# A change to a kernel

A Trainium2 kernel in raw Bass. Each change is traced through the code before it is run; then its result is given, and at the end why.

## The inputs

From the reference program:

~~~python
D_MODEL = 1024
BATCH = 1
SEQ = 256
DEPTH = 1
N_MIXERS = 2
RMS_EPS = 1e-5
SSD_EXPAND = 2
SSD_D_INNER = SSD_EXPAND * D_MODEL
SSD_HEADDIM = 64
SSD_N_HEADS = SSD_D_INNER // SSD_HEADDIM
SSD_N_GROUPS = 4
SSD_HEADS_PER_GROUP = SSD_N_HEADS // SSD_N_GROUPS
SSD_D_STATE = 128
SSD_D_CONV = 4
SSD_CHUNK = 128
SSD_GN = SSD_N_GROUPS * SSD_D_STATE
SSD_CONV_DIM = SSD_D_INNER + 2 * SSD_GN
SSD_IN_DIM = SSD_D_INNER + SSD_CONV_DIM + SSD_N_HEADS
DA_HEAD_DIM = 64
DA_N_HEADS = D_MODEL // (2 * DA_HEAD_DIM)
DA_Q_BLOCK = 128
MEM_LEN = 256
XA_N_HEADS = 4
XA_HEAD_DIM = D_MODEL // XA_N_HEADS
N_EXPERTS = 32
TOP_K = 4
D_FF = D_MODEL
SWIGLU_LIMIT = 7.0
SWIGLU_ALPHA = 1.702
MOE_BLOCK = 256
N_SSD_LAYERS = (DEPTH + N_MIXERS - 1) // N_MIXERS
N_DA_LAYERS = DEPTH // N_MIXERS
kernel_name = 'hybrid_ssd_diffattn_memxattn_moe'
~~~

The reference program's inputs, by name, type and shape:

~~~text
x: float32 [1, 256, 1024]
mem: float32 [1, 256, 1024]
mixer_norm: float32 [1, 1024]
xattn_norm: float32 [1, 1024]
mem_norm: float32 [1, 1024]
ffn_norm: float32 [1, 1024]
ssd_w_in: float32 [1, 1024, 5152]
ssd_conv_w: float32 [1, 4, 3072]
ssd_conv_b: float32 [1, 3072]
ssd_dt_bias: float32 [1, 32]
ssd_a_log: float32 [1, 32]
ssd_d: float32 [1, 32]
ssd_norm: float32 [1, 2048]
ssd_w_out: float32 [1, 2048, 1024]
da_w_qkv: float32 [0, 1024, 3072]
da_lambda_q1: float32 [0, 64]
da_lambda_k1: float32 [0, 64]
da_lambda_q2: float32 [0, 64]
da_lambda_k2: float32 [0, 64]
da_subln: float32 [0, 128]
da_w_o: float32 [0, 1024, 1024]
xa_w_q: float32 [1, 1024, 1024]
xa_w_kv: float32 [1, 1024, 2048]
xa_w_o: float32 [1, 1024, 1024]
moe_w_router: float32 [1, 1024, 32]
moe_b_router: float32 [1, 32]
moe_w_gate_up: float32 [1, 32, 1024, 2048]
moe_b_gate_up: float32 [1, 32, 2048]
moe_w_down: float32 [1, 32, 1024, 1024]
moe_b_down: float32 [1, 32, 1024]
final_norm: float32 [1024]
~~~

## The kernel

This version passes the check below. Parts that the changes do not touch are left out, as marked.

~~~python
from contextlib import ExitStack
import concourse.bass as bass
from concourse import mybir
F32 = mybir.dt.float32
F32R = mybir.dt.float32r
I32 = mybir.dt.int32
U32 = mybir.dt.uint32
ALU = mybir.AluOpType
ACT = mybir.ActivationFunctionType
AX_X = mybir.AxisListType.X
ds = bass.ds
P = 128
SEQ = 256
TC = SEQ // P
D = 1024
# ... lines 16 to 21 left out
NE, TOPK = 32, 4
SLOTS = 64
CHUNKS = SEQ // SLOTS
NCOL = NE * CHUNKS
DUMMY = NCOL
PAIRS = NE // 2
MAX_EXTRA = TOPK * SEQ // (SLOTS + 1)
# ... lines 29 to 31 left out
WP = 4096
EP = 2048
GP, DP = 4, 2
GR = 4
GJ = 2 * GP // GR
# ... lines 37 to 42 stand in the diff
          d_skip, ssd_norm, w_out, xa_w_q, xa_w_kv, xa_w_o, w_router, b_router, w_gate_up, b_gate_up,
          w_down, b_down, final_norm, out):
    with ExitStack() as ctx:
        def sb(name, shape, dt=F32):
            return ctx.enter_context(nc.sbuf_tensor(name, shape, dt))
        def sem(name):
            return ctx.enter_context(nc.semaphore(name))
# ... lines 50 to 58 left out
        def part(base, first, end, r=None, **sizes):
            v = base[:, first:end]
            return v.rearrange(r, **sizes) if r else v
# ... lines 62 to 66 left out
        odd_ring = nc.alloc_sbuf_tensor_at("odd_ring", [P, GP * WP], F32, offset=wring_at + 8 * WP)
# ... lines 68 to 102 left out
        g_ffn = part(sq, 0, D)
# ... lines 104 to 113 left out
        scatT = part(wring, 6144, 6400)
# ... lines 115 to 117 left out
        xn = part(wring, 0, 2048, r="p (t n) -> p t n", t=TC)
        gus = part(wring, 2048, 3072)
        gu = part(wring, 3072, 4096, r="p (a j h s) -> p a j h s", a=2, j=4, h=2)
        yg = part(wring, 2048, 4096, r="p (t n) -> p t n", t=TC)
        ysb = sb("ysb", [P, 512])
        state = ysb
        cst = sb("cst", [P, 4, P])
# ... lines 125 to 130 stand in the diff
        wrt = sb("wrt", [P, KD, NE])
        parT = sb("parT", [P, 168])
        convw_c, convb_c, g_mix, g_xa, g_mem, g_ssd, g_rt = 0, 96, 120, 128, 136, 144, 160
        bguT = sb("bguT", [P, NE * 16])
# ... lines 135 to 138 left out
        nrm = sb("nrm", [P, 6, 2])
        rst = sb("rst", [P, 6, 2])
# ... lines 141 to 152 left out
        mask4 = sb("mask4", [P, TC, NCOL])
        gate = sb("gate", [P, TC, NE])
# ... lines 155 to 158 left out
        nacx = mask4
# ... lines 160 to 164 left out
        col = sb("col", [P, 3])
        cnt = sb("cnt", [P, 3])
        pick = sb("pick", [P, 16])
        lst = sb("lst", [1, 48])
        lst_i = sb("lst_i", [1, 48], I32)
        ps_all = ctx.enter_context(nc.psum_tensor("ps", [P, 8 * 512], F32))
        ps = [ps_all[:, 512 * b:512 * (b + 1)] for b in range(8)]
        sums = ps_all[:, 4 * 512:8 * 512].rearrange("p (t n c) -> p t n c", n=2, t=TC)
        ld_x = [sem(f"ld_x{t}") for t in range(TC)]
        (ld_mem, ld_rows, ld_small, ld_bg, ld_g, ld_bdn, ld_wdt, ld_wrt, cst_step, cst_done) = (
            sem(n) for n in ("ld_mem", "ld_rows", "ld_small", "ld_bg", "ld_g", "ld_bdn", "ld_wdt",
                             "ld_wrt", "cst_step", "cst_done"))
        w_first = sem("w_first")
        w_ready = [sem(f"w_ready{s}") for s in range(3)]
        g_ready = [sem(f"g_ready{s}") for s in range(2 * GP)]
        d_ready = [sem(f"d_ready{s}") for s in range(DP)]
        dl_ready = [sem(f"dl_ready{s}") for s in range(4 * DP)]
        (par_ps, par_sb, std, normed, nt_ps, nt_dve, nt_act, dt_ps, dt_e, dt_s, da_ok, ac_ps,
         u_ps, conv_done, silu_done, z_ps, z_done, xs_ps, xs_done, bt_ps, bt_sb, dec_in, dec_ok) = (
            sem(n) for n in ("par_ps", "par_sb", "std", "normed", "nt_ps", "nt_dve",
# ... lines 185 to 187 left out
        acx_ok, rall_ok, l_ok = sem("acx_ok"), sem("rall_ok"), sem("l_ok")
        (prep_ps, cb_ok, exp_ok, mt_ok, main_ps, st_ok, xde_ok, y_read, u_ok, ssu_ok, kv_ps,
         kv_sb, stdu, un_ok, ut_ps, ut_hi, ut_lo, wo_ps, h_ok) = (
            sem(n) for n in ("prep_ps", "cb_ok", "exp_ok", "mt_ok", "main_ps", "st_ok",
                             "xde_ok", "y_read", "u_ok", "ssu_ok", "kv_ps", "kv_sb", "stdu", "un_ok", "ut_ps",
                             "ut_hi", "ut_lo", "wo_ps", "h_ok"))
        (q_ps, q_sb, sc_ps, nmax, pexp, pn_ok, pT_ps, pT_sb, pv_ps, pv_sb) = (
            sem(n) for n in ("q_ps", "q_sb", "sc_ps", "nmax", "pexp", "pn_ok", "pT_ps", "pT_sb", "pv_ps",
                             "pv_sb"))
        (rt_ps, lmax, rexp, mask_ok, gate_ok, rank_ps, cnt_ps, val_ok, pos_ps, pick_ok, lst_ps, lst_ok) = (
            sem(n) for n in ("rt_ps", "lmax", "rexp", "mask_ok", "gate_ok", "rank_ps", "cnt_ps", "val_ok",
                             "pos_ps", "pick_ok", "lst_ps", "lst_ok"))
        ld_gf, wh_ok, wl_ok, xz_hi, oh_ok = (
            sem(n) for n in ("ld_gf", "wh_ok", "wl_ok", "xz_hi", "oh_ok"))
        tap_ok = sem("tap_ok")
        dtT_ps, dtT_sb = sem("dtT_ps"), sem("dtT_sb")
        wo_half, gu_part = sem("wo_half"), sem("gu_part")
        hT_ps, hT_act, hT_dve, wrt_ok, lgT_ok, lg_ps, mask4_ok, first_ps, lim_ok = (
# ... lines 206 to 211 stand in the diff
        (hot_ok, gath_a, gath_b, xsa_ok, xsb_ok, gu_used, gus_act, gus_dve, t_ps, gate_b, up_b, sg_ok, act_ok, dn_used, y_ok,
         scat_ok, st_ps, sT_ok, fin_ps, stdf, o_ok, ld_out) = (
            sem(n) for n in ("hot_ok", "gath_a", "gath_b", "xsa_ok", "xsb_ok", "gu_used", "gus_act", "gus_dve", "t_ps", "gate_b",
                             "up_b", "sg_ok", "act_ok", "dn_used", "y_ok", "scat_ok", "st_ps", "sT_ok", "fin_ps",
# ... lines 216 to 269 left out
        def u_out(p, b, m):
            return ps[(0, 1, 6, 7)[2 * b + m]][:, 0:SEQ] if p == 0 else ps[2 * (p % 2) + b][:, SEQ * m:SEQ * (m + 1)]
# ... lines 272 to 275 left out
        def gu_slot(n):
            if n < GP:
                return slot(n)
            return part(odd_ring, WP * (n - GP), WP * (n - GP + 1))
        def gu_w(n):
            return gu_slot(n).rearrange("p (k n) -> p k n", k=2)
        def dn_w(s):
            return slot(GP + s).rearrange("p (k n) -> p k n", k=4)
        def dn_last(n):
            return gu_slot(n).rearrange("p (k n) -> p k n", k=4)
        def gu_group(odd, j):
            base = part(odd_ring, 0, GP * WP) if odd else part(ring, 0, GP * WP)
            return base[:, GS * WP * j:GS * WP * (j + 1)].rearrange("p (k n) -> p k n", k=GR)
        gu_rows = w_gate_up.rearrange("e (j p k) n -> e j p k n", p=P, k=GR)
        def gu_dram(e, s, k0, k1):
            return gu_rows[e, s // GS, :, 2 * (s % GS) + k0:2 * (s % GS) + k1, :]
        dn_dram = w_down.rearrange("e (s p k) n -> e s p k n", p=P, k=4)
        def load_gate_up(sp, e, odd, s):
            n = GP * odd + s
            sp.dma_start(gu_w(n), gu_dram(e, s, 0, 2)).then_inc(g_ready[n], 16)
        def load_down(sp, e, s):
            sp.dma_start(dn_w(s), dn_dram[e, s, :, :, :]).then_inc(d_ready[s], 16)
        def load_gate_up_row(sp, e, odd, s, kk):
            n = GP * odd + s
            sp.dma_start(gu_w(n)[:, kk:kk + 1, :], gu_dram(e, s, kk, kk + 1)).then_inc(g_ready[n], 16)
        def load_down_rows(sp, e, s, half):
            rows = slice(2 * half, 2 * half + 2)
# ... lines 303 to 313 stand in the diff
        @block.sync
        def _(sp):
            for t in range(TC):
                sp.dma_start(h[:, t, :], x[P * t:P * (t + 1), :]).then_inc(ld_x[t], 16)
# ... lines 318 to 346 left out
            sp.dma_start(g_ffn, ffn_norm.partition_broadcast(P)).then_inc(ld_g, 16)
# ... lines 348 to 359 left out
            sp.wait_ge(normed, 2 * 3 + TC)
# ... lines 361 to 364 left out
            for a in range(2):
                sp.wait_ge(gu_part, a + 1)
                sp.dma_start(gu_w(0)[:, 0:1, 1024 * a:1024 * (a + 1)],
                             gu_dram(2, 0, 0, 1)[:, :, 1024 * a:1024 * (a + 1)]).then_inc(g_ready[0], 16)
            for s in range(GP):
                if s:
                    sp.wait_ge(gu_part, s + 2)
                    load_gate_up_row(sp, 2, 0, s, 0)
# ... lines 373 to 380 stand in the diff
                for j in groups:
                    sp.wait_ge(gu_used, 2 * GP * i + (GP * (c - 2) + GS * (j + 1)))
                    load_gate_up_group(sp, e, c % 2, j)
            def reload_down(e, i, c):
# ... lines 385 to 406 stand in the diff
                sp.wait_ge(gu_used, GP * (NE - 2) + n + 1)
                for half in range(2):
                    rows = slice(2 * half, 2 * half + 2)
                    sp.dma_start(dn_last(n)[:, rows, :],
                                 dn_dram[NE - 2 + n // DP, n % DP, :, rows, :]).then_inc(dl_ready[2 * n + half], 16)
            sp.wait_ge(lst_ok, 1)
            extra = sp.value_load(lst_i[0:1, 32:33], min_val=0, max_val=MAX_EXTRA)
            with sp.If(extra > 0):
                sp.wait_ge(dn_used, DP * NE)
                with sp.Fori(0, EXTRA_PAIRS, 1) as q:
                    for c in range(2):
                        e = sp.value_load(lst_i[0:1, ds(2 * q + (16 + c), 1)], min_val=0, max_val=NE - 1)
                        reload_gate_up(e, q, NE + c)
                        reload_down(e, q, NE + c)
# ... lines 421 to 427 left out
        def _(pool):
# ... lines 429 to 434 left out
            nc.gpsimd.memset(ident, 0.0)
            settle(nc.gpsimd.memset(cst[:, 1:4, :], 1.0))
            nc.gpsimd.affine_select(out=ident, in_=ident, compare_op=ALU.not_equal, fill=1.0, base=0,
# ... lines 438 to 440 left out
            settle(nc.gpsimd.affine_select(out=stri, in_=stri, compare_op=ALU.is_gt, fill=0.0, base=0,
                                           pattern=[[1, P]], channel_multiplier=-1))
            settle(nc.gpsimd.iota(iota_i[:, :], pattern=[[0, 2], [1, SLOTS]], base=1, channel_multiplier=0))
            for chunk in range(CHUNKS):
                r = slice(NE * chunk, NE * (chunk + 1))
                settle(nc.gpsimd.iota(col_i[r, 0:1], pattern=[[0, 1]], base=NE * chunk - DUMMY, channel_multiplier=1))
                settle(nc.gpsimd.iota(col_i[r, 1:2], pattern=[[0, 1]], base=0, channel_multiplier=1))
                least = SLOTS * chunk if chunk else 2 * SEQ
                settle(nc.gpsimd.iota(col_i[r, 2:3], pattern=[[0, 1]], base=least, channel_multiplier=0))
            nc.gpsimd.tensor_copy(iota[:, :], iota_i[:, :])
            nc.gpsimd.tensor_copy(col[:, :], col_i[:, :]).then_inc(cst_done, 1)
            pool.wait_ge(acx_ok, 1)
            pool.wait_ge(z_ps, 6)
            for c in range(TC):
# ... lines 455 to 460 stand in the diff
            def take(n):
                pe.wait_ge(w_ready[wslot_of(n)], 16 * wloads(n))
                return wpiece(n)
            pe.wait_ge(cst_step, 1)
            for _ in range(WARM):
                mm(ps[0][:, 0:P], ones, ones, start=True, stop=True)
            pe.wait_ge(cst_step, 2)
            def parameters(t):
                pe.wait_ge(ld_rows, 112)
                tr(ps[7][:, 0:120], rows_a[0:120, :], ident[0:120, 0:120])
                tr(ps[7][:, 128:176], rows_b[0:48, :], ident[0:48, 0:48]).then_inc(par_ps, 1)
            def norm_transposes(n, src, bank0=0, filler=None):
                for t in range(TC):
                    pe.wait_ge(normed, 2 * n + t + 1)
                    for b in range(4):
                        for k in (2 * b, 2 * b + 1):
                            at_ = (k % 2) * SEQ + t * P
                            last = tr(ps[bank0 + b][:, at_:at_ + P], src[:, t, k * P:(k + 1) * P], ident)
# ... lines 479 to 486 left out
            def dt_and_biases():
                pe.wait_ge(ld_wdt, 16)
                for half in range(2):
                    for j in range(4):
                        last = mm(ps[4][HEADS * j:HEADS * (j + 1), 0:SEQ], wdt[:, 4 * half + j, :],
# ... lines 492 to 494 left out
                for n in range(4):
                    last = tr(ps[5][:, n * P:(n + 1) * P], bg_rows.rearrange("p (q j) -> p j q", j=4)[:, n, :], ident)
# ... lines 497 to 786 left out
            mm(ps[1][:, 0:NE], stri, mask[:, 0, :], start=True, stop=True)
            mm(ps[1][:, NE:2 * NE], stri, mask[:, 1, :], start=True, stop=False)
            mm(ps[1][:, NE:2 * NE], ones, mask[:, 0, :], start=False, stop=True).then_inc(rank_ps, 1)
            keep_warm(0, 2)
            pe.wait_ge(sums_ok, 1)
            G_BANK, D_BANK = 3, 2
            def first_gather(half, ms):
                for m in ms:
                    k = 4 * (m % 2) + 2 * (m // 2) + half
                    for t in range(TC):
                        last = mm(ps[(D_BANK, G_BANK)[half]][:, P * m:P * (m + 1)], xn[:, t, P * k:P * (k + 1)],
# ... lines 798 to 800 left out
            def gather_half(i, pair, half):
                if half == 0:
                    pe.wait_ge(hot_ok, i + (pair + 1))
                else:
                    pe.wait_ge(xsa_ok, i + (pair + 1))
                for m in range(4):
                    k = 4 * (m % 2) + 2 * (m // 2) + half
                    for t in range(TC):
                        last = mm(ps[G_BANK][:, P * m:P * (m + 1)], xn[:, t, P * k:P * (k + 1)],
                                  onehot[:, t, :, :], start=t == 0, stop=t == TC - 1)
                last.then_inc((gath_a, gath_b)[half], 1)
            def scatter_transpose(i, c):
                pe.wait_ge(scat_ok, 2 * i + c)
                for t in range(TC):
                    last = tr(ps[D_BANK][:, P * t:P * (t + 1)], scat[:, t, :], ident)
                last.then_inc(st_ps, 1)
            def gate_up(i, c, expert, first=False):
                for s in range(GP):
# ... lines 819 to 825 stand in the diff
                        for a in range(2):
                            for half in range(2):
                                c0 = 1024 * a + 512 * half
                                last = mm(ps[a][SLOTS * half:SLOTS * (half + 1), :], xs[:, m, c % 2, :],
                                          w[:, kk, c0:c0 + 512], start=s + kk == 0, stop=s + kk == GP)
                            if first and kk == 0 and (s == 0 or a == 1):
                                last.then_inc(gu_part, 1)
                        if first and s == 1 and kk == 0:
                            first_gather(1, (2, 3))
                    last.then_inc(gu_used, 1)
            def transposes(i, c):
                pe.wait_ge(gus_act, 2 * i + (c + 1))
                pe.wait_ge(gus_dve, 2 * i + (c + 1))
                for a in range(2):
                    for j in range(4):
                        c0 = 512 * a + P * j
                        last = tr(ps[a][:, P * j:P * (j + 1)], gus[:, c0:c0 + P], ident)
                    last.then_inc(t_ps, 1)
            def down(i, c):
                pe.wait_ge(act_ok, 2 * i + (c + 1))
                pe.wait_ge(sT_ok, 2 * i + (c + 1))
                for s in range(DP):
                    pe.wait_ge(d_ready[s], 32 * i + 16 * d_loads(s, c))
                    w = dn_w(s)
                    for kk in range(4):
                        k = 4 * s + kk
                        for half in range(2):
                            last = mm(ps[D_BANK][SLOTS * half:SLOTS * (half + 1), :], act[:, k, :],
                                      w[:, kk, 512 * half:512 * (half + 1)], start=k == 0, stop=k == KD - 1)
                    last.then_inc(dn_used, 1)
            def scatter(i, c, rows=scatT):
                pe.wait_ge(y_ok, 2 * i + (c + 1))
                for t in range(TC):
                    for half in range(2):
                        r = slice(SLOTS * half, SLOTS * (half + 1))
                        last = mm(ps[4 + 2 * t + half][:, :], rows[r, P * t:P * (t + 1)], ysb[r, :], start=False,
                                  stop=True, skip_group_check=True)
                return last
# ... lines 864 to 875 left out
            def last_experts(i):
                scatter_transpose(i, 1)
                pe.wait_ge(gate_b, 2 * i + 1)
                pe.wait_ge(up_b, 2 * i + 1)
                gate_up(i, 1, NE - 1)
                pe.wait_ge(act_ok, 2 * i + 1)
                pe.wait_ge(sT_ok, 2 * i + 1)
                last_down(0, D_BANK, act, (0,))
                transposes(i, 1)
                pe.wait_ge(scat_ok, 2 * i + 2)
                for t in range(TC):
                    last = tr(ps[G_BANK][:, P * t:P * (t + 1)], scat[:, t, :], ident)
                last.then_inc(st_ps, 1)
                last_down(0, D_BANK, act, (1, 2, 3))
                pe.wait_ge(sT_ok, 2 * i + 2)
                pe.wait_ge(act_ok, 2 * i + 2)
                last_down(1, G_BANK, act_last, (0, 1))
# ... lines 893 to 948 stand in the diff
                    gather_half(q, PAIRS, 0)
                    gather_half(q, PAIRS, 1)
                    for c in (NE, NE + 1):
                        pe.wait_ge(gate_b, 2 * q + c)
                        pe.wait_ge(up_b, 2 * q + c)
                        gate_up(q, c, c)
                        transposes(q, c)
                        scatter_transpose(q, c + 1)
                        down(q, c)
                        scatter(q, c)
                tr(ps[0][:, 0:P], ident, ident).then_inc(extra_ps, 1)
        @block.scalar
        def _(act_):
            def fn(out_, in_, func, **kw):
                return nc.scalar.activation(out_, in_, func, **kw)
# ... lines 964 to 967 left out
            def norm_stats(n, src, junk):
                for t in range(TC):
# ... lines 970 to 973 left out
                    fn(junk[:, t, :], src[:, t, :], ACT.Square, accum_out=nrm[:, n, t:t + 1])
                    act_.drain()
                    fn(nrm[:, n, t:t + 1], nrm[:, n, t:t + 1], ACT.Sqrt, bias=eps[:, 0:1],
                       scale=1.0 / D).then_inc(std, 1)
# ... lines 978 to 980 left out
            def first_rows():
                for k in (2, 3, 6, 7):
                    act_.wait_ge(nt_ps, k // 2 + 1)
                    fn(xT[:, k, :], ps[2 + k // 2][:, SEQ * (k % 2):SEQ * (k % 2 + 1)], ACT.Copy,
                       scale=parT[:, g_mix + k:g_mix + k + 1]).then_inc(nt_act, 1)
            def w_hi(n, half):
# ... lines 987 to 992 left out
                fn(hi, raw_, ACT.Copy).then_inc(wh_ok, 1)
# ... lines 994 to 1000 left out
            fn(xz[0], xT[:, :, :], ACT.Copy).then_inc(xz_hi, 1)
# ... lines 1002 to 1054 left out
            fn(btok, ps[7][:, :].rearrange("p (g n) -> p g n", g=GROUPS), ACT.Copy).then_inc(bt_sb, 1)
# ... lines 1056 to 1062 left out
            def state_out(i):
                if i % 2 == 0:
                    act_.wait_ge(main_ps, i + 1)
                    fn(state[:, :], ps[6][:, :], ACT.Copy).then_inc(st_ok, 1)
            def kv_out(i):
                act_.wait_ge(kv_ps, i + 1)
                src = ps[KV_BANK[i]][:, :]
                if i < 4:
                    fn(kT[:, 2 * i:2 * i + 2, :], src.rearrange("p (m s) -> p m s", m=2),
                       ACT.Copy).then_inc(kv_sb, 1)
                else:
                    n = (i - 4) // 2
                    fn(vv[:, i % 2, 512 * n:512 * (n + 1)], src, ACT.Copy).then_inc(kv_sb, 1)
# ... lines 1076 to 1141 left out
            for hd in range(XH):
                act_.wait_ge(pv_ps, hd + 1)
                fn(xo[hd // 2][0][:, 2 * (hd % 2):2 * (hd % 2) + 2, :], ps[hd][:, :].rearrange("p (m s) -> p m s", m=2),
                   ACT.Copy).then_inc(oh_ok, 1)
            w_hi(W_O + 1, 0)
            w_hi(W_O + 1, 1)
            def first_out(half):
                act_.wait_ge((first_ps, gath_b)[half], 1)
                fn(xs[:, 4 * half:4 * half + 4, :, :].rearrange("p m j c -> p (m j c)"), ps[2 + half][:, :],
                   ACT.Copy).then_inc((xsa_ok, xsb_ok)[half], 1)
            def tokens_out(i, pair, half):
                act_.wait_ge((gath_a, gath_b)[half], i + (pair + half))
                fn(xs[:, 4 * half:4 * half + 4, :, :].rearrange("p m j c -> p (m j c)"), ps[3][:, :],
                   ACT.Copy).then_inc((xsa_ok, xsb_ok)[half], 1)
            def scatter_out(i, c):
                act_.wait_ge(st_ps, 2 * i + c)
                fn(scatT[:, :], ps[2][:, 0:SEQ], ACT.Copy).then_inc(sT_ok, 1)
            def gate_out(i, c):
                act_.wait_ge(gu_used, 2 * GP * i + GP * (c + 1))
                fn(gus[:, 0:512].rearrange("p (j q) -> p j q", j=4), ps[0][:, :].rearrange("p (q j) -> p j q", j=4),
                   ACT.Copy).then_inc(gus_act, 1)
# ... lines 1163 to 1165 left out
            def down_out(i, c):
                act_.wait_ge(dn_used, 2 * DP * i + DP * (c + 1))
                fn(ysb[:, :], ps[2][:, :], ACT.Copy).then_inc(y_ok, 1)
            def hT_out(t):
                act_.wait_ge(hT_ps, 2 * t + 1)
                fn(xr[:, 0:4, P * t:P * (t + 1)], ps[2 * t][:, :].rearrange("p (k s) -> p k s", k=4),
                   ACT.Copy).then_inc(hT_act, 1)
            def sum_in(n, t):
                return fn(ps[4 + 2 * t + n][:, :], h[:, t, 512 * n:512 * (n + 1)], ACT.Copy)
# ... lines 1175 to 1178 left out
            fn(xn[:, 1, 0:512], h[:, 1, 0:512], ACT.Square, accum_out=nrm[:, 5, 0:1])
            act_.drain()
            fn(nrm[:, 5, 1:2], nrm[:, 5, 0:1], ACT.Identity, bias=eps[:, 0:1], scale=1.0 / D)
            sum_in(0, 1)
            act_.wait_ge(h_ok, 7)
            fn(xn[:, 0, :], h[:, 0, :], ACT.Square, accum_out=nrm[:, 3, 0:1])
            act_.drain()
            fn(nrm[:, 3, 0:1], nrm[:, 3, 0:1], ACT.Sqrt, bias=eps[:, 0:1], scale=1.0 / D).then_inc(std, 1)
# ... lines 1187 to 1190 left out
            fn(xn[:, 1, 512:1024], h[:, 1, 512:1024], ACT.Square, accum_out=nrm[:, 3, 1:2])
            act_.drain()
            fn(nrm[:, 3, 1:2], nrm[:, 3, 1:2], ACT.Sqrt, bias=nrm[:, 5, 1:2], scale=1.0 / D).then_inc(std, 1)
            sum_in(1, 1).then_inc(sums_ok, 1)
            act_.wait_ge(rt_ps, 1)
            fn(lgT, ps[0][:, 0:SEQ], ACT.Copy).then_inc(lgT_ok, 1)
            act_.wait_ge(lmax, 1)
            for t in range(TC):
                last = fn(gate[:, t, :], lg[:, t, :], ACT.Exp, bias=gsum[:, t, 0:1])
            last.then_inc(rexp, 1)
            first_out(0)
# ... lines 1202 to 1209 stand in the diff
                down_out(i, c - 1)
                sigmoid(i, c)
                if gathers:
                    tokens_out(i, 1, 1)
# ... lines 1214 to 1224 stand in the diff
                act_.wait_ge(dn_used, 2 * DP * i + DP * (c + 1))
                fn(ysb[:, :], ps[bank][:, :], ACT.Copy).then_inc(y_ok, 1)
            scatter_out(PAIRS - 1, 1)
            gate_out(PAIRS - 1, 1)
            act_.wait_ge(st_ps, NE)
            fn(scatT_last[:, :], ps[3][:, 0:SEQ], ACT.Copy).then_inc(sT_ok, 1)
            sigmoid(PAIRS - 1, 1)
            last_down_out(PAIRS - 1, 0, 2)
            last_down_out(PAIRS - 1, 1, 3)
            with act_.If(extra > 0):
                with act_.Fori(0, EXTRA_PAIRS, 1) as q:
                    tokens_out(q, PAIRS, 0)
                    tokens_out(q, PAIRS, 1)
# ... lines 1238 to 1245 left out
            for t in range(TC):
                if t:
                    act_.wait_ge(yg_ok, 1)
                fn(xn[:, t, :].rearrange("p (n c) -> p n c", n=2), sums[:, t, :, :], ACT.Square,
                   accum_out=nrm[:, 4 + t, 0:1]).then_inc(fsum, 1)
                act_.drain()
                fn(rst[:, 4, t:t + 1], nrm[:, 4 + t, 0:1], ACT.Sqrt, bias=eps[:, 0:1],
                   scale=1.0 / D).then_inc(stdf, 1)
            act_.wait_ge(r_ok, 1)
            fn(h[:, 1, 512:1024], yg[:, 1, 512:1024], ACT.Copy, scale=rst[:, 5, 1:2]).then_inc(o_last, 1)
        @block.vector
        def _(dve):
            v = nc.vector
            def norm_chunk(n, t, dst, src, gains=None):
                dve.wait_ge(std, 2 * n + t + 1)
                v.reciprocal(rst[:, n, t:t + 1], nrm[:, n, t:t + 1])
                dve.drain()
                norm_apply(n, t, dst, src, gains)
            def norm_apply(n, t, dst, src, gains):
                if gains is None:
                    v.tensor_scalar(dst[:, t, :], src[:, t, :], rst[:, n, t:t + 1], None,
                                    ALU.mult).then_inc(normed, 1)
                else:
                    v.scalar_tensor_tensor(out=dst[:, t, :].rearrange("q (k p) -> q k p", k=GR),
                                           in0=src[:, t, :].rearrange("q (p k) -> q k p", k=GR), scalar=rst[:, n, t:t + 1],
                                           in1=gains.rearrange("q (p k) -> q k p", k=GR), op0=ALU.mult,
                                           op1=ALU.mult).then_inc(normed, 1)
            def first_rows():
                for k in (0, 1, 4, 5):
                    dve.wait_ge(nt_ps, k // 2 + 1)
                    v.tensor_scalar(xT[:, k, :], ps[2 + k // 2][:, SEQ * (k % 2):SEQ * (k % 2 + 1)],
                                    parT[:, g_mix + k:g_mix + k + 1], None, ALU.mult).then_inc(nt_dve, 1)
# ... lines 1278 to 1318 left out
            v.tensor_copy(dtT, ps[4][:, 0:SEQ]).then_inc(dtT_sb, 1)
# ... lines 1320 to 1381 left out
            def group_row(i):
                g, c = i // 2, i % 2
                v.tensor_scalar(lrow[:, i % 2, :], nacx[:, c, :], ingrp[:, g:g + 1], None, ALU.mult).then_inc(l_ok, 1)
# ... lines 1385 to 1400 left out
            for n in range(8):
# ... lines 1402 to 1411 left out
                v.tensor_tensor(by_head(yb[:, t, cs]), by_head(ps[4 + t][:, :]), spread(small[:, 2, hs]),
                                ALU.mult).then_inc(xs_done, 1)
            w_lo(KV_PIECE[0], 1)
            def decays(i):
                g, c = i // 2, i % 2
                dve.wait_ge(prep_ps, i + 1)
                v.tensor_tensor(cbm[:, i % 2, :], ps[4][:, 0:P], tri, ALU.mult).then_inc(cb_ok, 1)
                if i + 2 < 2 * GROUPS:
                    group_row(i + 2)
            def state_rows(g):
# ... lines 1422 to 1424 left out
                v.tensor_tensor(by_head(xde), by_head(xd[:, 0, gs]), spread(dec[:, 0, hs]),
                                ALU.mult).then_inc(xde_ok, 1)
            def weigh(i):
                dve.wait_ge(exp_ok, i + 1)
                dve.wait_ge(cb_ok, i + 1)
                v.scalar_tensor_tensor(out=mt[:, i % 2, :, :], in0=mt[:, i % 2, :, :], scalar=1.0,
                                       in1=cbm[:, i % 2, :].unsqueeze(1).to_broadcast([P, HPG, P]), op0=ALU.min,
                                       op1=ALU.mult).then_inc(mt_ok, 1)
# ... lines 1433 to 1436 left out
            for i in range(2 * GROUPS):
# ... lines 1438 to 1450 left out
                v.tensor_tensor(yb[:, c, gs], yb[:, c, gs], ps[5][:, :], ALU.add).then_inc(y_read, 1)
# ... lines 1452 to 1455 left out
                v.tensor_tensor(yb[:, c, gs], yb[:, c, gs], zs[:, c, gs], ALU.mult).then_inc(u_ok, 1)
# ... lines 1457 to 1463 left out
            def u_norm(i):
                g, c = i // 2, i % 2
                gs = slice(GW_ * g, GW_ * (g + 1))
                v.tensor_scalar(yb[:, c, gs], yb[:, c, gs], rsu[:, i:i + 1], None, ALU.mult).then_inc(un_ok, 1)
# ... lines 1468 to 1490 left out
            def add_out(first, t, step=1):
                for n in range(2):
                    dve.wait_ge(wo_ps, first + (2 * t + n if step == 1 else t + step * n))
                    r = h[:, t, 512 * n:512 * (n + 1)]
                    v.tensor_tensor(r, r, ps[4 + 2 * n + t][:, :], ALU.add).then_inc(h_ok, 1)
# ... lines 1496 to 1519 left out
            for hd in range(XH):
                dve.wait_ge(pexp, hd + 1)
                v.reciprocal(att[:, 2, 2 * hd:2 * hd + 2], att[:, 1, 2 * hd:2 * hd + 2])
                dve.drain()
                for t in range(TC):
                    n = 2 * hd + t
                    v.tensor_scalar(pr[:, t, hd, :], pr[:, t, hd, :], att[:, 2, n:n + 1], None,
                                    ALU.mult).then_inc(pn_ok, 1)
# ... lines 1528 to 1540 left out
            v.tensor_tensor(wrt[:, :, :], wrt[:, :, :], parT[:, g_rt:g_rt + KD].unsqueeze(2).to_broadcast([P, KD, NE]),
                            ALU.mult).then_inc(wrt_ok, 1)
            v.memset(rank[:, :, NCOL:NCOL + 4], -1.0)
            dve.wait_ge(ld_g, 16)
# ... lines 1545 to 1548 left out
            def add_part(n, t):
                dve.wait_ge(wo_ps, 7 + 2 * n + t)
                r = h[:, t, 512 * n:512 * (n + 1)]
                v.tensor_tensor(r, r, ps[4 + 2 * t + n][:, :], ALU.add).then_inc(h_ok, 1)
            add_part(0, 0)
            add_part(0, 1)
            add_part(1, 0)
            add_part(1, 1)
            hT_out(0)
# ... lines 1558 to 1564 stand in the diff
                v.scalar_tensor_tensor(out=lg[:, t, :], in0=ps[2][:, NE * t:NE * (t + 1)], scalar=rst[:, 3, t:t + 1],
                                       in1=b_rt[:, :], op0=ALU.mult, op1=ALU.add)
            dve.drain()
            for t in range(TC):
                v.max(mx8[:, t, :], lg[:, t, :])
            dve.drain()
            v.tensor_scalar(gsum[:, :, 0], mx8[:, :, 0], -1.0, None, ALU.mult).then_inc(lmax, 1)
            v.memset(mx8[:, :, TOPK:8], 3e38)
            dve.drain()
            for t in range(TC):
# ... lines 1575 to 1582 stand in the diff
            dve.drain()
            v.tensor_tensor(onehot[:, :, :, :], iota[:, 0:SLOTS].unsqueeze(1).unsqueeze(1).to_broadcast([P, TC, 2, SLOTS]),
                            rank[:, :, 0:2].unsqueeze(3).to_broadcast([P, TC, 2, SLOTS]),
                            ALU.is_equal).then_inc(hot_ok, 1)
            dve.drain()
            dve.wait_ge(rexp, 1)
            v.tensor_tensor(gate[:, :, :], gate[:, :, :], mask[:, :, :], ALU.mult)
            dve.drain()
            v.tensor_reduce(gsum[:, :, 1], gate[:, :, :], AX_X, ALU.add)
            dve.drain()
            v.reciprocal(gsum[:, :, 0], gsum[:, :, 1])
# ... lines 1594 to 1599 left out
            def scatter_rows(column, expert):
                for t in range(TC):
                    last = v.tensor_scalar(scat[:, t, :], iota[:, :], rank[:, t, ds(column, 1)],
                                           gate[:, t, ds(expert, 1)], ALU.is_equal, ALU.mult)
                last.then_inc(scat_ok, 1)
            def up_out(i, c):
                dve.wait_ge(gu_used, 2 * GP * i + GP * (c + 1))
                v.tensor_copy(gus[:, 512:1024].rearrange("p (j q) -> p j q", j=4),
                              ps[1][:, :].rearrange("p (q j) -> p j q", j=4)).then_inc(gus_dve, 1)
            def swiglu(i, c, expert, out=act):
                b4 = bguT[:, ds(expert * 16, 16)].rearrange("p (a h j) -> p a j h", a=2, h=2)
                for a in range(2):
                    dve.wait_ge(t_ps, 4 * i + (2 * c + a + 1))
                    v.tensor_tensor(gu[:, a, :, :, :], ps[a][:, :].rearrange("p (j h s) -> p j h s", j=4, h=2),
                                    b4[:, a, :, :].unsqueeze(3).to_broadcast([P, 4, 2, SLOTS]),
                                    ALU.add).then_inc((gate_b, up_b)[a], 1)
# ... lines 1616 to 1619 left out
                v.scalar_tensor_tensor(out=gu[:, 1, :, :, :], in0=gu[:, 1, :, :, :], scalar=1.0,
                                       in1=gu[:, 0, :, :, :], op0=ALU.add, op1=ALU.mult)
                dve.drain()
                dve.wait_ge(sg_ok, 2 * i + (c + 1))
                v.tensor_tensor(out[:, :, :].rearrange("p (h j) s -> p j h s", h=2), gu[:, 1, :, :, :],
                                sg[:, :, :, :], ALU.mult).then_inc(act_ok, 1)
            v.tensor_tensor(gate[:, :, :], gate[:, :, :], gsum[:, :, 0].unsqueeze(2).to_broadcast([P, TC, NE]),
                            ALU.mult).then_inc(gate_ok, 1)
            dve.drain()
            scatter_rows(0, 0)
            for t in range(TC):
                last = v.tensor_copy(mask4[:, t, :].rearrange("p (c e) -> p c e", e=NE),
                                     mask[:, t, :].unsqueeze(1).to_broadcast([P, CHUNKS, NE]))
            last.then_inc(mask4_ok, 1)
            for chunk in range(1, CHUNKS):
                v.tensor_scalar(rank[:, :, NE * chunk:NE * (chunk + 1)], rank[:, :, 0:NE], -1.0 * SLOTS * chunk, None,
# ... lines 1636 to 1642 stand in the diff
                    one_hot(1, 2 * i + 3).then_inc(hot_ok, 1)
# ... lines 1644 to 1670 stand in the diff
            with dve.If(extra > 0):
                with dve.Fori(0, EXTRA_PAIRS, 1) as q:
                    columns = [dve.value_load(lst_i[0:1, ds(2 * q + j, 1)], min_val=0, max_val=DUMMY)
                               for j in range(2)]
                    dve.wait_ge(gath_b, q + PAIRS)
                    one_hot(0, columns[0])
                    one_hot(1, columns[1]).then_inc(hot_ok, 1)
                    for j in range(2):
                        c = NE + j
                        expert = dve.value_load(lst_i[0:1, ds(2 * q + (16 + j), 1)], min_val=0, max_val=NE - 1)
                        dve.wait_ge(st_ps, 2 * q + c)
                        scatter_rows(columns[j], expert)
                        up_out(q, c)
                        swiglu(q, c, expert)
# ... lines 1685 to 1687 left out
            for t in (1, 0):
                if t == 0:
                    dve.wait_ge(fsum, 1)
                v.tensor_tensor(yg[:, t, :].rearrange("p (n c) -> p n c", n=2), sums[:, t, :, :],
                                g_fin.rearrange("p (n c) -> p n c", n=2), ALU.mult).then_inc(yg_ok, 1)
            for t in range(TC):
                dve.wait_ge(stdf, t + 1)
                r = v.reciprocal(rst[:, 5, t:t + 1], rst[:, 4, t:t + 1])
# ... lines 1696 to 1698 left out
                for n in range(2 - t):
                    v.tensor_scalar(h[:, t, 512 * n:512 * (n + 1)], yg[:, t, 512 * n:512 * (n + 1)],
                                    rst[:, 5, t:t + 1], None, ALU.mult).then_inc(o_ok, 1)
# ... lines 1702 to 1721 left out
~~~

## The check

Each version is built for the chip and then run in the instruction-level simulator with its race detector on. The run must end, and the outputs must be finite and agree with the reference within bounds. A version can fail by a data race, a semaphore race, a deadlock, NaN or inf, wrong values, a read of memory that it has not written, or a refusal by the build. The simulator fills memory that was never written with NaN and refuses most reads of bytes that still belong to an earlier tile. The race detector takes semaphore waits and drains, with what follows from them, as order. Queue order serves between TensorE's matmuls and transposes, except in the row-tile case below; on another engine it does not order a compute instruction's write after an earlier compute instruction's read, whatever the distance. It also counts as data races, when nothing orders them, two engines on one PSUM bank and 32-partition quadrant, reads included; two matmuls from different row tiles of one tiling mode into one bank and quadrant; and two Pool instructions in which different Q7 cores both read or both write the same 16 partitions, the cores being counted from each operand's start partition. A wait on an engine's compute instruction covers its earlier compute instructions. Most reads of SBUF or PSUM bytes last written under another tensor's name are refused, padding included.

## Change 1, to the kernel above

~~~diff
--- before.py
+++ after.py
@@ -37,6 +37,8 @@
 GS = GR // 2
 RSLOTS = 8
 MIDDLE = 8
+BY_PIECES = (3, 4, 31)
+AHEAD = ((0, 4), (25, 2), (26, 0))
 HSLOTS = 4
 WARM = 17
 def build(nc, x, mem, mixer_norm, xattn_norm, mem_norm, ffn_norm, w_in, conv_w, conv_b, dt_bias, a_log,
@@ -125,6 +127,7 @@
         ident, tri, stri, ones = (cst[:, n, :] for n in range(4))
         wdt_f, wdt_at = big("wdt", KD * HEADS)
         wdt = part(wdt_f, 0, KD * HEADS, r="p (k h) -> p k h", k=KD)
+        gateT = part(wdt_f, 0, SEQ)
         lrow = nc.alloc_sbuf_tensor_at("lrow", [P, TC, P], F32R, offset=wdt_at)
         by8 = sb("by8", [P, HPG])
         ingrp = sb("ingrp", [P, GROUPS])
@@ -206,6 +209,7 @@
             sem(n) for n in ("hT_ps", "hT_act", "hT_dve", "wrt_ok", "lgT_ok", "lg_ps", "mask4_ok", "first_ps",
                              "lim_ok"))
         wq_ok = sem("wq_ok")
+        rst_ok = sem("rst_ok")
         sums_ok, extra_ps = sem("sums_ok"), sem("extra_ps")
         r_ok, o_last, yg_ok, fsum = sem("r_ok"), sem("o_last"), sem("yg_ok"), sem("fsum")
         hot_first, gT_ps, gT_ok = sem("hot_first"), sem("gT_ps"), sem("gT_ok")
@@ -303,11 +307,16 @@
             sp.dma_start(dn_w(s)[:, rows, :], dn_dram[e, s, :, rows, :]).then_inc(d_ready[s], 16)
         def load_gate_up_group(sp, e, odd, j):
             sp.dma_start(gu_group(odd, j), gu_rows[e, j, :, :, :]).then_inc(g_ready[GP * odd + GS * j], 16)
-        def g_loads(n, c):
-            extra = (0 if n == GP + 1 else 1) if n >= GP else 0 if c < 2 else 1 if n else 2
-            if n % GS == 0:
-                return c // 2 + 1 + extra
-            return min(c // 2, 1) + 1 + extra + (1 if n >= GP and c >= NE - 1 else 0)
+        def transfers(n, e):
+            if e % 2 != n // GP:
+                return 0
+            if e == 1:
+                return 1 if n == GP + 1 else 2
+            if e == 2:
+                return 2 if n else 3
+            return 1 if e == 0 or e in BY_PIECES or n % GS == 0 else 0
+        def g_loads(n, e):
+            return sum(transfers(n, x) for x in range(e + 1))
         def d_loads(s, c):
             return (c + 1 if c < NE else c - 1) + (1 if s == 0 else 0)
         block = ctx.enter_context(nc.Block())
@@ -373,8 +382,8 @@
                 sp.wait_ge(gu_used, s + 1)
                 load_gate_up_row(sp, 2, 0, s, 1)
             sp.dma_start(bdn[0:NE, :], b_down).then_inc(ld_bdn, 16)
-            def reload_pieces(e):
-                for s in range(GP):
+            def reload_pieces(e, pieces_):
+                for s in pieces_:
                     sp.wait_ge(gu_used, GP * (e - 2) + s + 1)
                     load_gate_up(sp, e, e % 2, s)
             def reload_gate_up(e, i, c, groups=range(GJ)):
@@ -385,22 +394,16 @@
                 for s in range(DP):
                     sp.wait_ge(dn_used, 2 * DP * i + (DP * (c - 1) + s + 1))
                     load_down(sp, e, s)
-            reload_pieces(3)
-            reload_down(1, 0, 1)
-            reload_gate_up(4, 0, 4)
-            reload_down(2, 0, 2)
-            with sp.Fori(1, PAIRS - 4, 1) as i:
-                for c in (1, 2):
-                    reload_gate_up(2 * i + (c + 2), i, c + 2)
-                    reload_down(2 * i + c, i, c)
-            reload_gate_up(NE - 5, 0, NE - 5, range(0, GJ // 2))
-            reload_down(NE - 7, 0, NE - 7)
-            reload_gate_up(NE - 5, 0, NE - 5, range(GJ // 2, GJ))
-            for e in range(NE - 6, NE - 3):
-                reload_down(e, 0, e)
-                reload_gate_up(e + 2, 0, e + 2)
-            reload_down(NE - 3, 0, NE - 3)
-            reload_pieces(NE - 1)
+            for c in range(1, NE - 2):
+                e = c + 2
+                ahead = [n for first, n in AHEAD if c >= first][-1]
+                for part_, s0, s1 in ((0, 0, ahead), (1, ahead, GP)):
+                    if part_:
+                        reload_down(c, 0, c)
+                    if e in BY_PIECES:
+                        reload_pieces(e, range(s0, s1))
+                    else:
+                        reload_gate_up(e, 0, e, range(s0 // GS, s1 // GS))
             sp.wait_ge(cnt_ps, 1)
             sp.dma_start(g_fin, final_norm.partition_broadcast(P)).then_inc(ld_gf, 16)
             for n in range(2 * DP):
@@ -455,6 +458,14 @@
                 nc.gpsimd.tensor_tensor(rall[:, c, :, :], by8[:, :].unsqueeze(2).to_broadcast([P, HPG, P]),
                                         acx[:, c, :].unsqueeze(1).to_broadcast([P, HPG, P]),
                                         ALU.mult).then_inc(rall_ok, 1)
+            pool.wait_ge(ld_g, 16)
+            pool.wait_ge(std, 2 * 3 + TC)
+            nc.gpsimd.tensor_tensor(xn[:, 1, :].rearrange("q (k p) -> q k p", k=GR),
+                                    h[:, 1, :].rearrange("q (p k) -> q k p", k=GR),
+                                    g_ffn.rearrange("q (p k) -> q k p", k=GR), ALU.mult)
+            pool.drain()
+            pool.wait_ge(rst_ok, 1)
+            nc.gpsimd.tensor_scalar(xn[:, 1, :], xn[:, 1, :], rst[:, 3, 1:2], None, ALU.mult).then_inc(normed, 1)
         @block.tensor
         def _(pe):
             mm, tr = nc.tensor.matmul, nc.tensor.transpose
@@ -819,7 +830,8 @@
                     if s % 2 == 0:
                         pe.wait_ge((xsa_ok, xsb_ok)[s // 2], i + (c // 2 + 1))
                     n = GP * (c % 2) + s
-                    pe.wait_ge(g_ready[n], 16 * i + 16 * g_loads(n, c) if n % GS == 0 else 16 * g_loads(n, expert))
+                    pe.wait_ge(g_ready[n], 16 * i + 16 * (g_loads(n, expert) - (expert - c) // 2) if n % GS == 0 else
+                               16 * g_loads(n, expert))
                     w = gu_w(n)
                     for kk in range(2):
                         m = 4 * (s // 2) + 2 * kk + s % 2
@@ -893,56 +905,69 @@
                 scatter(i, 0)
                 last_down(1, G_BANK, act_last, (2, 3))
                 scatter(i, 1, scatT_last).then_inc(fin_ps, 1)
-            def regular(i, c, expert, gathers=True):
-                scatter_transpose(i, c)
-                pe.wait_ge(gate_b, 2 * i + c)
-                pe.wait_ge(up_b, 2 * i + c)
-                gate_up(i, c, expert)
-                if gathers:
-                    gather_half(i, 1, 0)
-                down(i, c - 1)
-                transposes(i, c)
-                scatter(i, c - 1)
-                if gathers:
-                    gather_half(i, 1, 1)
-            def biases_and_list():
+            def turn_gate():
                 pe.wait_ge(gate_ok, 1)
                 for t in range(TC):
-                    last = tr(ps[D_BANK][0:NE, P * t:P * (t + 1)], gate[:, t, :], ident)
+                    last = tr(ps[G_BANK][0:NE, P * t:P * (t + 1)], gate[:, t, :], ident)
                 last.then_inc(gT_ps, 1)
+            def biases_and_counts():
                 pe.wait_ge(gT_ok, 1)
                 pe.wait_ge(ld_bdn, 16)
                 for n in range(2):
                     for t in range(TC):
-                        mm(ps[4 + 2 * t + n][:, :], scatT[0:NE, P * t:P * (t + 1)],
+                        mm(ps[4 + 2 * t + n][:, :], gateT[0:NE, P * t:P * (t + 1)],
                            bdn[0:NE, 512 * n:512 * (n + 1)], start=False, stop=True, skip_group_check=True)
                 pe.wait_ge(mask4_ok, 1)
                 for t in range(TC):
-                    last = mm(ps[D_BANK][:, 256:257], mask4[:, t, :], ones[:, 0:1], start=t == 0, stop=t == TC - 1)
+                    last = mm(ps[G_BANK][:, 256:257], mask4[:, t, :], ones[:, 0:1], start=t == 0, stop=t == TC - 1)
                 last.then_inc(cnt_ps, 1)
+            def places():
                 pe.wait_ge(val_ok, 1)
-                mm(ps[D_BANK][:, 258:259], stri, cnt[:, 0:1], start=True, stop=True).then_inc(pos_ps, 1)
+                mm(ps[G_BANK][:, 258:259], stri, cnt[:, 0:1], start=True, stop=True).then_inc(pos_ps, 1)
+            def overflow_list():
                 pe.wait_ge(pick_ok, 1)
-                mm(ps[D_BANK][0:1, 272:288], col[:, 0:1], pick[:, :], start=True, stop=True)
-                mm(ps[D_BANK][0:1, 288:304], col[:, 1:2], pick[:, :], start=True, stop=True)
-                mm(ps[D_BANK][0:1, 304:305], cnt[:, 0:1], ones[:, 0:1], start=True, stop=True).then_inc(lst_ps, 1)
-                pe.wait_ge(lst_ok, 1)
+                mm(ps[G_BANK][0:1, 272:288], col[:, 0:1], pick[:, :], start=True, stop=True)
+                mm(ps[G_BANK][0:1, 288:304], col[:, 1:2], pick[:, :], start=True, stop=True)
+                mm(ps[G_BANK][0:1, 304:305], cnt[:, 0:1], ones[:, 0:1], start=True, stop=True).then_inc(lst_ps, 1)
+            def regular(i, c, expert, gathers=True, lists=False):
+                scatter_transpose(i, c)
+                if lists:
+                    turn_gate()
+                pe.wait_ge(gate_b, 2 * i + c)
+                pe.wait_ge(up_b, 2 * i + c)
+                gate_up(i, c, expert)
+                if lists:
+                    biases_and_counts()
+                if gathers:
+                    gather_half(i, 1, 0)
+                down(i, c - 1)
+                if lists:
+                    places()
+                transposes(i, c)
+                scatter(i, c - 1)
+                if lists:
+                    overflow_list()
+                if gathers:
+                    gather_half(i, 1, 1)
             pe.wait_ge(hot_ok, 1)
             pe.wait_ge(normed, 2 * 3 + TC)
             first_gather(0, (0, 1, 2, 3))
             first_gather(1, (0, 1))
             gate_up(0, 0, 0, True)
             transposes(0, 0)
-            regular(0, 1, 1)
-            regular(0, 2, 2, False)
-            with pe.Fori(1, MIDDLE, 1) as i:
-                regular(i, 1, 3)
-                regular(i, 2, 4, False)
-            biases_and_list()
+            for i in range(0, 2):
+                regular(i, 1, 2 * i + 1)
+                regular(i, 2, 2 * i + 2, False)
+            with pe.Fori(2, MIDDLE, 1) as i:
+                regular(i, 1, 5)
+                regular(i, 2, 6, False)
+            regular(MIDDLE, 1, 2 * MIDDLE + 1)
+            regular(MIDDLE, 2, 2 * MIDDLE + 2, False, True)
+            pe.wait_ge(lst_ok, 1)
             extra = pe.value_load(lst_i[0:1, 32:33], min_val=0, max_val=MAX_EXTRA)
-            with pe.Fori(MIDDLE, PAIRS - 1, 1) as i:
-                regular(i, 1, 3)
-                regular(i, 2, 4, False)
+            with pe.Fori(MIDDLE + 1, 15, 1) as i:
+                regular(i, 1, 2 * MIDDLE + 3)
+                regular(i, 2, 2 * MIDDLE + 4, False)
             last_experts(PAIRS - 1)
             with pe.If(extra > 0):
                 with pe.Fori(0, EXTRA_PAIRS, 1) as q:
@@ -1202,8 +1227,11 @@
             first_out(1)
             gate_out(0, 0)
             sigmoid(0, 0)
-            def regular(i, c, gathers=True):
+            def regular(i, c, gathers=True, lists=False):
                 scatter_out(i, c)
+                if lists:
+                    act_.wait_ge(gT_ps, 1)
+                    fn(gateT[0:NE, :], ps[3][0:NE, 0:SEQ], ACT.Copy).then_inc(gT_ok, 1)
                 gate_out(i, c)
                 if gathers:
                     tokens_out(i, 1, 0)
@@ -1214,11 +1242,11 @@
             with act_.Fori(0, MIDDLE, 1) as i:
                 regular(i, 1)
                 regular(i, 2, False)
-            act_.wait_ge(gT_ps, 1)
-            fn(scatT[0:NE, :], ps[2][0:NE, 0:SEQ], ACT.Copy).then_inc(gT_ok, 1)
+            regular(MIDDLE, 1)
+            regular(MIDDLE, 2, False, True)
             act_.wait_ge(lst_ok, 1)
             extra = act_.value_load(lst_i[0:1, 32:33], min_val=0, max_val=MAX_EXTRA)
-            with act_.Fori(MIDDLE, PAIRS - 1, 1) as i:
+            with act_.Fori(MIDDLE + 1, PAIRS - 1, 1) as i:
                 regular(i, 1)
                 regular(i, 2, False)
             def last_down_out(i, c, bank):
@@ -1558,7 +1586,7 @@
             hT_out(1)
             norm_chunk(3, 0, xn, h, g_ffn)
             dve.wait_ge(std, 2 * 3 + TC)
-            v.reciprocal(rst[:, 3, 1:2], nrm[:, 3, 1:2])
+            v.reciprocal(rst[:, 3, 1:2], nrm[:, 3, 1:2]).then_inc(rst_ok, 1)
             dve.drain()
             dve.wait_ge(lg_ps, 1)
             for t in range(TC):
@@ -1575,8 +1603,6 @@
                 v.match_replace(rest[:, t, :], mx8[:, t, :], lg[:, t, :], -3e38)
             dve.drain()
             v.tensor_tensor(mask[:, :, :], rest, lg[:, :, :], ALU.not_equal).then_inc(mask_ok, 1)
-            norm_apply(3, 1, xn, h, g_ffn)
-            dve.drain()
             dve.wait_ge(rank_ps, 1)
             v.scalar_tensor_tensor(out=rank[:, :, 0:NE], in0=ps[1][:, 0:2 * NE].rearrange("p (t n) -> p t n", t=TC),
                                    scalar=1.0, in1=mask[:, :, :], op0=ALU.add, op1=ALU.mult)
@@ -1636,7 +1662,7 @@
                                 ALU.add)
             up_out(0, 0)
             swiglu(0, 0, 0)
-            def regular(i, c, gathers=True, out=act):
+            def regular(i, c, gathers=True, out=act, lists=False):
                 if gathers:
                     dve.wait_ge(gath_b, i + 1)
                     one_hot(0, 2 * i + 2)
@@ -1644,27 +1670,33 @@
                 dve.wait_ge(st_ps, 2 * i + c)
                 scatter_rows(2 * i + c, 2 * i + c)
                 up_out(i, c)
+                if lists:
+                    overflow_places()
                 swiglu(i, c, 2 * i + c, out)
-            def overflow_list():
+                if lists:
+                    overflow_list()
+            def overflow_places():
                 dve.wait_ge(cnt_ps, 1)
-                v.tensor_tensor(cnt[:, 0:1], ps[2][:, 256:257], col[:, 2:3], ALU.is_gt).then_inc(val_ok, 1)
+                v.tensor_tensor(cnt[:, 0:1], ps[3][:, 256:257], col[:, 2:3], ALU.is_gt).then_inc(val_ok, 1)
                 dve.wait_ge(pos_ps, 1)
-                v.tensor_copy(cnt[:, 1:2], ps[2][:, 258:259])
+                v.tensor_copy(cnt[:, 1:2], ps[3][:, 258:259])
                 dve.drain()
                 v.tensor_scalar(pick[:, :], iota0[:, 0:16], cnt[:, 1:2], cnt[:, 0:1], ALU.is_equal,
                                 ALU.mult).then_inc(pick_ok, 1)
+            def overflow_list():
                 dve.wait_ge(lst_ps, 1)
-                v.tensor_scalar(lst[0:1, 0:16], ps[2][0:1, 272:288], float(DUMMY), None, ALU.add)
-                v.tensor_copy(lst[0:1, 16:33], ps[2][0:1, 288:305])
+                v.tensor_scalar(lst[0:1, 0:16], ps[3][0:1, 272:288], float(DUMMY), None, ALU.add)
+                v.tensor_copy(lst[0:1, 16:33], ps[3][0:1, 288:305])
                 dve.drain()
                 v.tensor_copy(lst_i[0:1, 0:33], lst[0:1, 0:33]).then_inc(lst_ok, 1)
             with dve.Fori(0, MIDDLE, 1) as i:
                 regular(i, 1)
                 regular(i, 2, False)
-            overflow_list()
+            regular(MIDDLE, 1)
+            regular(MIDDLE, 2, False, lists=True)
             dve.wait_ge(lst_ok, 1)
             extra = dve.value_load(lst_i[0:1, 32:33], min_val=0, max_val=MAX_EXTRA)
-            with dve.Fori(MIDDLE, PAIRS - 1, 1) as i:
+            with dve.Fori(MIDDLE + 1, PAIRS - 1, 1) as i:
                 regular(i, 1)
                 regular(i, 2, False)
             regular(PAIRS - 1, 1, False, act_last)
~~~

### Trace

1. Inventory, in the diff's order.
   - Constants `BY_PIECES` and `AHEAD` are added.
   - `gateT` is a view of `wdt_f`, 256 columns. Semaphore `rst_ok` is added.
   - `transfers` and a new `g_loads` replace the count formula for `g_ready[0..7]`.
   - The SP reload schedule is unrolled for c = 1..29.
   - Pool now computes `xn[:, 1, :]` from `h`, `g_ffn` and `rst`, and increments `normed`.
   - The `gate_up` wait value changes.
   - PE splits the bias and list work and moves it from bank 2 to bank 3, inside `regular(MIDDLE, 2, ...)`. Its loops become 0..1 unrolled, 2..7, 8 unrolled, 9..14.
   - ACT copies bank 3 to `gateT` inside `regular`, and DVE splits its list work and reads bank 3.
   - DVE loses `norm_apply(3, 1, ...)` and one drain, and its second reciprocal increments `rst_ok`.

2. Do the `g_ready` counts still match? For slot 4, expert 1 brings 2 transfers, expert 3 one and expert 5 one, so `g_loads(4, 5)` = 4. The loop wait at i=2, c=1 subtracts (5-1)//2 = 2 and adds i=2, giving 4. At i=8 with expert 17, `g_loads` = 10, minus 8, plus 8 = 10. Slot 0 with expert 6 has 1+3+1+1 = 6; minus 2 plus 2 = 6. Slot 5 holds 1 (expert 1), 2 (expert 3), and 3 at expert 31 by pieces. Group loads increment only the slots with `n % GS == 0`. The overflow experts give `(expert - c) // 2` = 0 and slot 0 a count of 19 at expert 32: 1, 3, then 15. The counts agree.

3. Does the SP order change? For c=1..24, `ahead` is 4, so the gate-up loads come first and then `reload_down(c, 0, c)`. At c=25 the split is 2, so expert 27 is halved around down 25. From c=26 to 29 the down load is first, and c=29 ends with expert 31 by pieces. The thresholds `GP * (e - 2) + s + 1` and the group form agree with the former sequence. Nothing moves.

4. Pool's new work. Is `h[:, 1, :]` final when read? Pool waits `std` 8, the increment of the ACT Sqrt that follows ACT's own squares of both halves of `h[:, 1]`; that wait also covers ACT's junk writes into `xn[:, 1, ...]`. `g_ffn` is covered by `ld_g` 16. The in-place second operation follows `pool.drain()` and `rst_ok`. All operands lie in SBUF, so Pool may touch them.

5. Can `normed` reach its values in the wrong order? DVE gives 7 in `norm_chunk(3, 0, ...)` before the reciprocal that increments `rst_ok`. Pool's 8 comes after `rst_ok`, and a wait on an engine's compute instruction covers its earlier compute instructions. The printed SP and PE waits use 8, so they see both halves of `xn`.

6. The removed DVE drain stood between the write of `mask` and its read with `ps[1]`. The read waits for `rank_ps`, incremented by matmuls that themselves read `mask`; PE's `mask_ok` wait is in omitted lines. With that wait, the order runs through PE.

7. `gateT` sits on `wdt`, last read long before by the dt matmuls and, as `lrow`, by the SSD part. ACT writes rows 0..31 under the `wdt_f` name before PE reads `gateT[0:NE, ...]`, with `gT_ok` between. KD*HEADS is 8*32 = 256 columns, which equals SEQ. It fits.

8. Do the list waits form a cycle at i=8, c=2? PE does the scatter transpose, then the gate transposes (`gT_ps`). ACT takes `scatter_out`, then `gT_ps`, then `gT_ok`. PE runs gate-up, biases and `cnt_ps`; DVE runs `up_out` and gives `val_ok`. PE's `down(8, 1)` needs `act_ok` 18 from the earlier `swiglu`, then `places` gives `pos_ps`, DVE gives `pick_ok`, PE transposes, scatters and gives `lst_ps`, and DVE finishes after `swiglu`. No cycle.

9. Bank 3 is now shared with the gathers. Who last reads it before the gate transposes? PE's `regular(MIDDLE, 1, ...)` has `gathers=True`, so its last call is `gather_half(8, 1, 1)`: eight matmuls into `ps[G_BANK]`, ending in `gath_b` = 10 (1 from the first gather, 9 from i=0..8). ACT's last call in `regular(8, 1)` is `tokens_out(8, 1, 1)`: `act_.wait_ge(gath_b, 10)`, then a copy of `ps[3][:, :]` that increments `xsb_ok` to 10.

10. PE goes straight on to `regular(8, 2, ..., False, True)`. `scatter_transpose(8, 2)` waits `scat_ok` 18 and writes bank 2. `turn_gate()` waits `gate_ok` 1, met before the first expert, and writes `tr(ps[G_BANK][0:NE, ...], gate[:, t, :], ident)`. Does either wait cover ACT's copy?

11. `scat_ok`: `scatter_rows(0, 0)` gives 1, and DVE's `regular(8, 1)` gives 18. Before it DVE waits `gath_b` 9 (the previous pair's gather) and `st_ps` 17, raised by PE at the start of `regular(8, 1)`. Neither follows `gath_b` 10, so 18 cannot imply a copy that starts only after `gath_b` 10.

12. Other candidates on PE: the `gate_b` and `up_b` 18 waits and the `xsa_ok`/`xsb_ok` waits in `gate_up` come after `turn_gate()`. `y_ok` in `scatter(8, 0)` came before the gather. So no wait lies between ACT's copy of bank 3 and the gate transposes. PE's queue orders its own writes only.

13. The overlap is real: the copy reads all 128 partitions of bank 3, and the transposes write partitions 0..31, columns 0..255, of that bank. The Trainium skill's PSUM page says that TensorE writing a bank and quadrant while ScalarE reads it raises a collision and corrupts the read, with no arbitration. Only two short transposes into bank 2 separate the gather from the overwrite, while ACT's copy covers 512 columns. If the copy lost the race, `xs` for expert 18 would also hold gate values.

14. Remaining uses of bank 3. `biases_and_counts` follows `gT_ok` and so ACT's gate copy. `places` follows `val_ok`, and PE's list matmuls follow `pick_ok`. The next gather in bank 3, at i=9, follows `pe.wait_ge(lst_ok, 1)`. These are ordered.

15. Weighing: loads, counts, Pool's normalisation and the list handshakes hold. The one fault is the write of `ps[3]` by `turn_gate` against ACT's `tokens_out(8, 1, 1)`, unordered on every schedule and met in the main path at i=8, whether or not an expert overflows. The forecast is a data race on PSUM bank 3.

Verdict before the run: it fails with a data race (chance of passing: 4 in 100).

### Result

The version failed with a data race.

~~~text
PsumBankConflict: PSUM bank conflict (core 0): Activation READ(ps) and the earlier PE WRITE(ps) both use PSUM bank 3, partitions 0-31, and nothing orders them: the earlier instruction is PE instruction #3071 and engine Activation is only synchronized with PE instructions through #3067.
Prior Instruction I-3445 :  PE Matmult out=[dt.float32@ps_set+1664:[[4096, 32], [1, 128]]] in=[dt.float32@cst_set:[[512, 128], [1, 128]], dt.float32@gate_set+32:[[64, 128], [1, 32]]] start_tensor_calc=True stop_tensor_calc=True is_transpose=True tile_size=(128, 32) tile_position=(0, 0)  update:S[gT_ps]++1
Current Instruction I-4590 : ACT Activation wait:S[gath_b]>=10 out=[dt.float32@wring_set+4608:[[12288, 128], [1, 512]]] in=[dt.float32@ps_set+1536:[[4096, 128], [1, 512]], 0, 1, 0] func=ActivationFunctionType.Copy  update:S[xsb_ok]++1
~~~

## Trying a fix

Step 12 found this fault: I-3445 is turn_gate's transpose into ps[G_BANK], and I-4590 is tokens_out(8, 1, 1), waiting for gath_b 10. PE needs that copy's xsb_ok count, 1 + 9 = MIDDLE + 2, before the first transpose; step 14's other bank 3 handoffs are already ordered.

~~~diff
--- before.py
+++ after.py
@@ -908,4 +908,5 @@
             def turn_gate():
                 pe.wait_ge(gate_ok, 1)
+                pe.wait_ge(xsb_ok, MIDDLE + 2)
                 for t in range(TC):
                     last = tr(ps[G_BANK][0:NE, P * t:P * (t + 1)], gate[:, t, :], ident)
~~~

ACT's copy of bank 3 raises xsb_ok to 10, so the new wait puts the gate transposes after that read. The copy needs only gath_b 10 and earlier work, none of it behind turn_gate, so no cycle appears. gate_up already waits for the same count at i=8, c=2. The remaining risk is a second fault hidden in Pool's normalisation, the gateT alias or the later bank 3 handshakes; the traced orders make that unlikely. Chance of passing: 86 in 100.

The patched version passed the check.

The run confirms that with `pe.wait_ge(xsb_ok, MIDDLE + 2)` the whole program passes the check, bank 3 included; the patched version was not run on a chip. The patch cures the fault. The wait also holds back the gate transposes in expert 18's turn, and the `gate_up` pieces that need only the `xsa_ok` half, until ACT's copy is done. The printed code shows no second place to mend.

## Why change 1 failed

The deciding rule is the check's, and the PSUM page supports it: two engines may not be on one bank and quadrant unordered. Before the change these transposes used `D_BANK`, after `scatter(7, 1)` had waited for `y_ok` 16, ACT's last bank 2 copy. A chip is exposed too: the PSUM page gives `PSUM_COLLISION` and a possibly corrupt read. That was not run.

The trace in hindsight. The forecast before the first run was right. Steps 9 to 12 decided it, and their counts recompute.

Step 3's statement that the thresholds and the group form agree with the former sequence, so that nothing moves, is false for expert 4: it was loaded by groups in the first kernel and now comes by pieces, as `BY_PIECES` says. `transfers` counts those pieces, so the loads still agree.

What step 13 says of expert 18 holds for expert 19 too. `one_hot` fills columns `2 * i + 2` and `2 * i + 3`, and each 128-column block of the gather holds both slots, so experts 18 and 19 are both exposed.

Step 6 rested on a `mask_ok` wait in left-out lines, and step 7's "last read long before" on left-out SSD code. The failing run had passed step 6's read, which comes before `hot_ok` 1, without a report, but stopped before ACT wrote `gateT`. The patched version keeps both parts unchanged, so the checker accepts them, along with the load counts and list handshakes of steps 2 and 8. The messages do not show whether an expert overflowed, so step 2's counts for the overflow experts rest on the code alone.

To carry over. When PE work is moved to another PSUM bank or to another place in the PE order, find the other engines' accesses to that bank and quadrant on both sides of the new write, and check that a wait, or a chain of waits, orders each of them against it. A PE wait that comes only after the write, such as the one in `gate_up`, does not order an earlier read before it.
